# A change to a kernel

A Trainium2 kernel in raw Bass. Each change is traced through the code before it is run; then its result is given, and at the end why.

## The inputs

From the reference program:

~~~python
D_MODEL = 1024
BATCH = 1
SEQ = 512
DEPTH = 1
N_META = 16
POOL_WIDTH = D_MODEL // 2
POOL_WINDOWS = (2, 4, 8, 16)
POOL_GROUP = POOL_WIDTH // len(POOL_WINDOWS)
N_HEADS = 8
HEAD_DIM = 64
ATTN_WIDTH = N_HEADS * HEAD_DIM
Q_BLOCK = 128
RMS_EPS = 1e-6
IN_SIZES = (POOL_WIDTH, POOL_WIDTH, ATTN_WIDTH, ATTN_WIDTH, ATTN_WIDTH, ATTN_WIDTH, N_HEADS, D_MODEL, D_MODEL)
N_IN = 2 * POOL_WIDTH + 4 * ATTN_WIDTH + N_HEADS + 2 * D_MODEL
CHUNK = 64
TOKEN_BLOCK = 128
EPS = 1e-6
SB_HEADS = 8
SB_HEAD_DIM = 64
SB_WIDTH = SB_HEADS * SB_HEAD_DIM
MLA_HEADS = 8
MLA_NOPE_DIM = 64
MLA_ROPE_DIM = 32
MLA_QK_DIM = MLA_NOPE_DIM + MLA_ROPE_DIM
MLA_V_DIM = 64
MLA_Q_RANK = 384
MLA_KV_RANK = 256
MLA_WIDTH = MLA_HEADS * MLA_V_DIM
ROPE_THETA = 10000.0
MIX_WIDTH = SB_WIDTH + MLA_WIDTH
IN_SPLITS = (SB_WIDTH, 2 * SB_WIDTH, 3 * SB_WIDTH,
             3 * SB_WIDTH + MLA_Q_RANK,
             3 * SB_WIDTH + MLA_Q_RANK + MLA_KV_RANK)
PEER_HEADS = 8
PEER_N_KEYS = 128
def setup_inputs(seed=0):
    out = dict(first_inputs(seed))
    for name, value in second_inputs(seed + 1).items():
        if name != "x":
            out[name + "_2"] = value
    return out
def setup_inputs(seed=0):
    import zlib
    import numpy as np
    out = dict(_drawn_inputs(seed))
    spreads = {}
    factors = {'norm_g': 5.179,
     'attn_norm_2': 2.85,
     'cq_norm_2': 5.763,
     'ckv_norm_2': 3.749,
     'q_norm_2': 5.486,
     'k_norm_2': 6.265,
     'sb_out_norm_2': 5.436,
     'mla_out_norm_2': 5.411,
     'ffn_norm_2': 8.0,
     'peer_w_q_2': 5.318,
     'peer_sub_keys_2': 5.292,
     'peer_u_2': 5.856,
     'peer_v_2': 5.298}
    for name, (base, spread) in spreads.items():
        noise = np.random.default_rng([zlib.crc32(name.encode()), seed]).standard_normal(out[name].shape)
        drawn = base * np.exp(spread * noise) if base else spread * noise
        out[name] = __import__('jax').numpy.asarray(drawn.astype(out[name].dtype))
    for name, factor in factors.items():
        out[name] = (out[name] * factor).astype(out[name].dtype)
    return out
~~~

## The kernel

This version passes the check below. Parts that the changes do not touch are left out, as marked.

~~~python
from contextlib import ExitStack
from itertools import chain
import numpy as np
import concourse.bass as bass
from concourse import mybir
ALU = mybir.AluOpType
ACT = mybir.ActivationFunctionType
F32 = mybir.dt.float32
# ... lines 9 to 14 stand in the diff
T = 512
NT = T // P
META = 16
L = META + T
KC = D // P
H = 8
HD = 64
# ... lines 22 to 24 left out
BELOW = -3e38
CQ, CKV, ROPE = 384, 256, 32
LAT = CQ + CKV + ROPE
QK = 96
NK = 128
TOPK = 16
# ... lines 31 to 33 left out
TP2 = float(np.float32(np.round((TWO_PI - TP1) * 2**21) / 2**21))
TP3 = float(np.float32(TWO_PI - TP1 - TP2))
MAGIC = 1.5 * 2**23
G = 2
TG = NT // G
W = TG * P
LG = META + W
SLOTS = 5
SW = 2048
UNITS = 129
# ... lines 44 to 49 stand in the diff
def build(nc, a, out):
    ctx = ExitStack()
    with ctx:
        def sb(name, shape, dt=F32):
            return ctx.enter_context(nc.sbuf_tensor("sb_" + name, shape, dt))
        def sem(name):
            return ctx.enter_context(nc.semaphore(name))
# ... lines 57 to 72 left out
        angle = sb("angle", [P, 2, NT * ROPE // 2])
        posi = sb("posi", [P, NT], I32)
        posf = sb("posf", [P, NT])
        iota = sb("iota", [P, NK])
        utail = sb("utail", [P, CH, META])
        poolw = sb("poolw", [P, CH, P])
        f_w = sb("f_w", [P, KC, H])
        idx = sb("idx", [P, NT, H * TOPK], U32)
# ... lines 81 to 87 stand in the diff
            n = int(np.prod(shape))
            assert at + n <= AW, (at, n, AW)
            v = arena[:, at:at + n]
            if len(shape) == 2:
                v = v.rearrange("p (a b) -> p a b", a=shape[0])
            elif len(shape) == 3:
                v = v.rearrange("p (a b c) -> p a b c", a=shape[0], b=shape[1])
            return v
        at = 0
# ... lines 97 to 107 left out
        kT = cut(first_at, CH, L)
        vtok = cut(first_at + CH * L, NT, T)
        vmeta = cut(first_at + CH * L + NT * T, T)
        assert CH * L + NT * T + T <= at - first_at
# ... lines 112 to 129 stand in the diff
        za = cut(tb + KC * LG + CH * W, CH, W)
        zp = cut(tb + KC * LG + 2 * CH * W, CH, W)
        gates_at = tb + KC * LG + 3 * CH * W
        gate = cut(gates_at, 2, KC, W)
# ... lines 134 to 142 left out
        assert CH * LG + 5 * LG <= 3 * D
# ... lines 144 to 162 left out
        pq = cut(scratch + 8 * T + KC * P, 2, 4, P)
        assert max(scratch + 8 * T + KC * P + 8 * P, rows_at + 4 * H * QK + 2 * H * ROPE) <= layer_end
        early = [cut(layer_end + n * D, D) for n in range(EARLY_BUFS)]
        diag = poolw
# ... lines 167 to 173 stand in the diff
        x2r = cut(tb, TG, D)
        ostage = cut(tb + TG * D, D)
        last_scores = (UNITS - 5) % SLOTS
        gathered = list(early)
# ... lines 178 to 185 left out
        OVER = range(len(gathered), len(gathered) + (HALF * TG * P) // D - TG - 1)
# ... lines 187 to 189 left out
        w_landed = [sem(f"w_landed{i}") for i in range(SLOTS)]
        x_in = sem("x_in"); gain_in = sem("gain_in"); small_in = sem("small_in"); xres_in = sem("xres_in")
        grow_in = sem("grow_in"); consts = sem("consts"); pool_chain = sem("pool_chain")
        dense_done = sem("dense_done"); act_evac = sem("act_evac"); dve_evac = sem("dve_evac")
        act_chain = sem("act_chain"); dve_chain = sem("dve_chain")
        ss_done = sem("ss_done"); norm_rms = sem("norm_rms"); xn_done = sem("xn_done")
        tanh_done = sem("tanh_done"); pooled = sem("pooled"); decay_x = sem("decay_x")
        decay_ln = sem("decay_ln"); decay_done = sem("decay_done")
        s_done = sem("s_done"); max_done = sem("max_done"); exp_done = sem("exp_done")
        norm_done = sem("norm_done"); pT_done = sem("pT_done"); pT_copied = sem("pT_copied")
        pv_done = sem("pv_done"); y_done = sem("y_done"); merged_done = sem("merged_done")
        x1_done = sem("x1_done"); x1_ss = sem("x1_ss"); x1_rms = sem("x1_rms"); xn2_done = sem("xn2_done")
        rope_arg = sem("rope_arg"); trig_done = sem("trig_done")
        lat_ss = sem("lat_ss"); lat_rms = sem("lat_rms"); lat_norm = sem("lat_norm")
        row_sq = sem("row_sq"); rows_squared = sem("rows_squared"); row_rms = sem("row_rms")
        rope_done = sem("rope_done")
        osq_done = sem("osq_done"); og_done = sem("og_done"); oss_done = sem("oss_done")
        oms_done = sem("oms_done"); out_rms = sem("out_rms")
        s2_done = [sem("sb_scores"), sem("ml_scores")]; exp2_done = [sem("sb_exp"), sem("ml_exp")]
        ml_max = sem("ml_max"); ml_norm = sem("ml_norm")
        pT2_done = [sem("sb_pT"), sem("ml_pT")]; pT2_copied = [sem("sb_pT_copied"), sem("ml_pT_copied")]
        pv2_done = sem("pv2_done")
        z_abs = sem("z_abs"); sp_done = sem("sp_done"); zr_done = sem("zr_done")
# ... lines 213 to 219 stand in the diff
        acc_read = sem("acc_read"); out_sent = sem("out_sent")
        rank_ready = sem("rank_ready"); rank_mm = sem("rank_mm"); rank_copied = sem("rank_copied")
        pick_ones = sem("pick_ones"); pick_done = sem("pick_done"); pick_scaled = sem("pick_scaled"); pick_used = sem("pick_used"); spread_done = sem("spread_done")
        d_used = sem("d_used")
        tile_landed = {b: sem(f"tile{b}") for b in RING}
        plan, index = [], {}
        def group(tag, bank, by):
            index[tag] = len(plan)
# ... lines 228 to 233 left out
        def evac_count(tag):
            n = index[tag]
            by = plan[n][1]
            return evac_sem[by], sum(b == by for _, b in plan[:n + 1])
        def wait_evac(eng, tag):
            s, n = evac_count(tag)
            eng.wait_ge(s, n)
        def wait_group(eng, tag):
            eng.wait_ge(dense_done, index[tag] + 1)
        def bank(tag):
            return psum[:, plan[index[tag]][0], :]
        def wait_bank(pe, tag):
            n = index[tag]
            before = [m for m in range(n) if plan[m][0] == plan[n][0]]
            if before:
                by = plan[before[-1]][1]
                pe.wait_ge(evac_sem[by], sum(b == by for _, b in plan[:before[-1] + 1]))
        GATES = [(s, c) for s in range(2) for c in range(KC // 2)]
        before_attention, dense_a, dense_v = {}, {}, {}
        for g in range(G):
# ... lines 254 to 308 left out
            dense_a[g] = sum(b == "A" for _, b in plan)
            dense_v[g] = sum(b == "V" for _, b in plan)
        PREP = [("xT", 0), ("xT", 1), ("q", 0), ("q", 1), ("s", 0), ("q", 2), ("s", 1), ("q", 3), ("s", 2), ("s", 3)]
        NP = len(PREP)
# ... lines 313 to 371 left out
        def scores_of(t):
            if t % TG == 0:
                return sc
            if t < TG:
                return x1.rearrange("p a b -> p (a b)").rearrange("p (a b) -> p a b", b=P)
            return wring[:, last_scores, :].rearrange("p (a b) -> p a b", b=P)
# ... lines 378 to 386 left out
        CHUNKS = NT * H
        def head(kind, k, rows=range(TOPK)):
# ... lines 389 to 399 left out
        def beside_second(b):
            v0 = sum(vector_rows(m) for m in range(b))
            t0 = sum(tensor_rows(m) for m in range(b))
            return BY_VECTOR[v0:v0 + vector_rows(b)] + BY_TENSOR[t0:t0 + tensor_rows(b)]
        WITH_TILES = range(19, 25)
        LATER = [("u", k) for k in range(27, CHUNKS)] + [("v", 19)]
        LAST = range(20, CHUNKS)
        order_of_dmas = [row for k in range(EARLY_CHUNKS) for row in head("u", k)]
        order_of_dmas += [("d", i, 0) for i in range(NK)] + head("u", 16)
# ... lines 409 to 415 left out
        assert GATHERS == len(place) == CHUNKS * TOPK + (CHUNKS - EARLY_CHUNKS) * TOPK + NK
        LATE = EARLY_CHUNKS * TOPK
        ROWS = LATE + NK
# ... lines 419 to 422 left out
        for k in range(EARLY_CHUNKS, CHUNKS):
# ... lines 424 to 442 left out
        for n in range(GATHERS):
            b = buf(n)
            had[n] = seen.get(b)
            way = b, order_of_dmas[n][0] == "d"
            uses[way] = uses.get(way, 0) + 1
            count_of[n] = 16 * uses[way]
            seen[b] = n
        def wait_buffer(eng, n):
            b = buf(n)
            if had[n] is not None:
                kind, k, j = order_of_dmas[had[n]]
                if kind == "u":
                    eng.wait_ge(u_used, TOPK * k + j + 1)
                elif kind == "d":
                    eng.wait_ge(d_used, k + 1)
                else:
                    eng.wait_ge(vector_used if on_vector(k, j) else v_used, v_at[k, j] + 1)
            elif b in KEYS:
                eng.wait_ge(s2_done[0], NA * G)
                eng.wait_ge(s2_done[1], NA * G)
                eng.wait_ge(pv2_done, NA * G)
            elif b in RING:
# ... lines 465 to 473 stand in the diff
            for n, (src, _) in enumerate(units):
                if n >= SLOTS:
                    sp.wait_ge(*units[n - SLOTS][1])
                if n == 2:
# ... lines 478 to 485 left out
            sp.wait_ge(d_used, NK)
# ... lines 487 to 493 left out
        def _(gp):
            count = [0]
            def link(ins):
                count[0] += 1
                ins.then_inc(pool_chain, 1)
                gp.wait_ge(pool_chain, count[0])
# ... lines 500 to 503 left out
            for j in range(ROPE // 2):
                nc.gpsimd.memset(freq[:, j:j + 1], float(INV_FREQ[j]))
# ... lines 506 to 515 left out
            nc.gpsimd.iota(iota[:], [[1, NK]], base=0, channel_multiplier=0,
                           allow_small_or_imprecise_dtypes=True)
            link(nc.gpsimd.memset(masks[0:64, 2, 64:P], NEG))
            gp.sem_inc(consts, 1)
            def column(at, n, src):
                gp.dma_start(gains[:, at:at + n], src.rearrange("(c p) -> p c", p=P),
                             allow_slow_non_contiguous=True).then_inc(small_in, 16)
            gp.dma_start(f_w[:], chunks(w_in[:, F:F + H]), allow_slow_non_contiguous=True).then_inc(small_in, 16)
            gp.dma_start(gains[0:H, 40:41], a["b_forget"].rearrange("a h -> h a"),
                         allow_slow_non_contiguous=True).then_inc(small_in, 16)
            gp.dma_start(poolw[:], a["pool_w"][0].rearrange("g c d -> c g d")).then_inc(small_in, 16)
            column(GP, 4, a["pool_scale"][0])
            gp.dma_start(gain_row[:], a["final_norm_g"].partition_broadcast(P)).then_inc(small_in, 16)
            column(GA2, 8, a["attn_norm_2"][0])
            column(GC, 3, a["cq_norm_2"][0])
            column(GKV, 2, a["ckv_norm_2"][0])
            column(GSB, 4, a["sb_out_norm_2"][0])
            column(GML, 4, a["mla_out_norm_2"][0])
            gp.dma_start(posi[:], a["positions_2"].rearrange("a (t p) -> p (a t)", p=P),
# ... lines 535 to 544 stand in the diff
                table = a["peer_u_2" if kind == "u" else "peer_v_2"][0]
                t, at_ = k // H, (k % H) * TOPK + j
                nc.gpsimd.indirect_dma_start(gathered[buf(n)], None, table,
                                             bass.IndirectOffsetOnAxis(ap=idx[:, t, at_:at_ + 1], axis=0))\
# ... lines 549 to 551 left out
        def _(act):
            done = [0]
            count = [0]
            def link(ins):
                count[0] += 1
                ins.then_inc(act_chain, 1)
                act.wait_ge(act_chain, count[0])
            def freed(ins, tag):
                done[0] += 1
                assert evac_count(tag) == (act_evac, done[0]), tag
# ... lines 562 to 661 left out
            def first_output(g):
                if g:
                    act.wait_ge(x2_sent, 16 * TG)
                    act.wait_ge(p_xn, TG)
                    act.wait_ge(top_done, TG * H)
# ... lines 667 to 751 left out
            def evac_prep(t, n):
                kind, j = PREP[n]
                act.wait_ge(prep_mm, NP * t + n + 1)
                src = prep_ps(t, n).rearrange("p (a b) -> p a b", b=P)
                if kind == "s":
# ... lines 757 to 759 left out
                    elif t == 2:
                        act.wait_ge(top_done, H)
# ... lines 762 to 766 left out
                nc.scalar.copy(dst, src).then_inc(prep_evac, 1)
# ... lines 768 to 851 left out
            def exp_soft(k):
                t, c = divmod(k, H)
                cols = slice(c * TOPK, (c + 1) * TOPK)
                act.wait_ge(soft_in, k + 1)
                nc.scalar.activation(soft[:, t, cols], soft[:, t, cols], ACT.Exp,
                                     accum_out=pstat[:, 0, k:k + 1]).then_inc(soft_exp, 1)
            def gelu(k0, k1):
                t = k0 // H
                act.wait_ge(u_used, k1 * TOPK)
                cols = slice((k0 % H) * TOPK, (k0 % H + k1 - k0) * TOPK)
                nc.scalar.activation(coef[:, t, cols], coef[:, t, cols], ACT.Gelu).then_inc(gelu_done, k1 - k0)
# ... lines 863 to 873 left out
            def diagonals(k):
                t, c = divmod(k, H)
                act.wait_ge(coef_done, k + 1)
                for j in range(TOPK):
# ... lines 878 to 884 left out
                    yield
            def scaled(b):
                t, at_ = divmod(b % BUILDS * PICK, P)
                act.wait_ge(pick_ones, b + 1)
                for n in range(PICK):
                    last = nc.scalar.activation(pick_a[:, b % 2, n, :], pick_a[:, b % 2, n, :], ACT.Copy,
                                                scale=rank_t[:, 2 * TG + t, at_ + n:at_ + n + 1])
                last.then_inc(pick_scaled, 1)
            def spread(b):
                half, q = divmod(b, BUILDS)
                t, at_ = divmod(q * PICK, P)
                act.wait_ge(pick_used, b + 1)
                if half and q == 0:
                    act.wait_ge(d_used, HALF)
                nc.scalar.copy(dense_w[:, :, t, at_:at_ + PICK],
                               psum[:, 4 + b % 2, :].rearrange("p (s i) -> p i s", s=PICK)).then_inc(spread_done, 1)
            act.wait_ge(rank_mm, 1)
            nc.scalar.copy(rank_t[:, 0:2 * TG, :], psum[:, 4, :].rearrange("p (a b) -> p a b", b=P))\
                .then_inc(rank_copied, 1)
            act.wait_ge(rank_mm, 2)
            nc.scalar.copy(rank_t[:, 2 * TG:3 * TG, :], psum[:, 5, 0:TG * P].rearrange("p (a b) -> p a b", b=P))\
# ... lines 906 to 928 left out
            for k in range(24, CHUNKS - 1):
                exp_soft(k)
                gelu(k, k + 1)
            for k in LAST:
                if k == LAST[2]:
                    exp_soft(CHUNKS - 1)
                    gelu(CHUNKS - 1, CHUNKS)
# ... lines 936 to 938 left out
        def _(dve):
            done = [0]
            count = [0]
            def link(ins):
                count[0] += 1
                ins.then_inc(dve_chain, 1)
                dve.wait_ge(dve_chain, count[0])
            def freed(ins, tag):
                done[0] += 1
                assert evac_count(tag) == (dve_evac, done[0]), tag
                ins.then_inc(dve_evac, 1)
            def refine(r, total, n=1):
                rows_, w = r.shape
                t0, t1 = newton[0:rows_, 0, 0:w], newton[0:rows_, 1, 0:w]
                link(nc.vector.scalar_tensor_tensor(t0, total, n * EPS, r, ALU.add, ALU.mult))
                link(nc.vector.scalar_tensor_tensor(t1, t0, -0.5 / n, r, ALU.mult, ALU.mult))
                link(nc.vector.scalar_tensor_tensor(r, t1, 1.5, r, ALU.add, ALU.mult))
            routed = [0] * NT
# ... lines 957 to 1016 stand in the diff
                for j in range(TOPK):
                    n = place["u", k, j]
                    s = c * TOPK + j
                    dve.wait_ge(landed[buf(n)], count_of[n])
                    nc.vector.tensor_tensor_reduce(out=gathered[buf(n)], in0=gathered[buf(n)],
                                                   in1=xn[:, t % TG, :], scale=1.0, scalar=0.0, op0=ALU.mult,
                                                   op1=ALU.add, accum_out=coef[:, t, s:s + 1]).then_inc(u_used, 1)
                    yield
            def weigh(k):
                t, c = divmod(k, H)
                cols = slice(c * TOPK, (c + 1) * TOPK)
# ... lines 1028 to 1030 left out
                nc.vector.scalar_tensor_tensor(coef[:, t, cols], coef[:, t, cols], pstat[:, 1, k:k + 1],
                                               soft[:, t, cols], ALU.mult, ALU.mult).then_inc(coef_done, 1)
            def rows_of_tile(t):
                return x2r[:, t, :] if t < TG else x1[:, t % TG, :]
            def added(k):
                t, c = divmod(k, H)
                for j in range(TOPK):
# ... lines 1038 to 1045 left out
                    nc.vector.scalar_tensor_tensor(rows_of_tile(t), gathered[buf(n)], coef[:, t, s:s + 1],
                                                   rows_of_tile(t), ALU.mult, ALU.add).then_inc(vector_used, 1)
                    yield
            def finish(t):
                if t < TG:
                    dve.wait_ge(d_used, NK)
                    dve.wait_ge(x2_back, 16 * TG)
                else:
                    dve.wait_ge(v_used, sum(not on_vector(k, j) for k in range(EARLY_CHUNKS, H * t + H)
                                            for j in range(TOPK)))
                mine = sum(on_vector(k, j) for k in range(EARLY_CHUNKS, H * t + H) for j in range(TOPK))
                if t >= TG:
                    dve.wait_ge(vector_used, mine)
                if t:
                    dve.wait_ge(out_sent, 16 * t)
                rows_of = rows_of_tile(t)
                nc.vector.tensor_tensor(ostage[:], rows_of, sums_of(t).rearrange("p a b -> p (a b)"),
# ... lines 1063 to 1072 stand in the diff
                    yield from tops_of(H + 2 * k - 2, H + 2 * k - 1)
                    yield from dots(k)
                for k in range(1 + H // 2, 2 * H):
                    yield from dots(k)
                split()
                early_over[0] = True
                yield from tops_of(2 * H, 2 * H + 1)
                while not dense_over[0]:
                    yield
# ... lines 1082 to 1084 left out
                yield from tops_of(18, 19)
                for _ in first_rows:
                    pass
                beside = chain(*[dots(k) for k in U_FIRST])
                for b in range(BUILDS):
                    picks(b)
# ... lines 1091 to 1097 stand in the diff
                        if k == WITH_TILES[0] and j < 8:
                            next(pieces, None)
                        yield
                    weigh(k - LAG)
                for _ in pieces:
                    yield
                beside = chain(dots(25), added(SHARED), dots(26))
                for b in range(BUILDS):
                    picks(BUILDS + b)
                    for _ in range(vector_rows(b)):
# ... lines 1108 to 1114 stand in the diff
                        for _ in dots(k):
                            next(pieces, None)
                            yield
                        while k_w <= k - LAG:
                            weigh(k_w)
                            k_w += 1
                    else:
                        yield from added(k)
                for _ in pieces:
                    yield
                weigh(CHUNKS - 2)
                for k in LAST:
                    yield from added(k)
                    if k == LAST[2]:
                        weigh(CHUNKS - 1)
                    if k in (25, 26, 27):
                        finish(k - 25)
# ... lines 1132 to 1137 stand in the diff
                nc.vector.tensor_copy(rank[:], rank_u[:]).then_inc(rank_ready, 1)
            def picks(b):
                half, q = divmod(b, BUILDS)
                t, at_ = divmod(q * PICK, P)
# ... lines 1142 to 1145 left out
                first_, second_ = [rank_t[:, n * TG + t, at_:at_ + PICK].unsqueeze(2) for n in range(2)]
                nc.vector.tensor_tensor(pick_a[:, b % 2], first_.to_broadcast([P, PICK, HALF]),
                                        iota[:, HALF * half:HALF * (half + 1)].unsqueeze(1)
                                        .to_broadcast([P, PICK, HALF]), ALU.is_equal).then_inc(pick_ones, 1)
                nc.vector.tensor_tensor(pick_j[b % 2], second_.to_broadcast([P, PICK, NK]),
                                        iota[:].unsqueeze(1).to_broadcast([P, PICK, NK]), ALU.is_equal)\
# ... lines 1152 to 1168 left out
            def first_dense(g):
                dve.wait_ge(gain_in, 16)
                for c in (1, 3):
                    wait_group(dve, f"hT{g}{c}")
                    freed(nc.vector.tensor_tensor(hT[:, 2 * c:2 * c + 2, META:LG],
                                                  bank(f"hT{g}{c}").rearrange("p (a b) -> p a b", a=2),
                                                  gains[:, GN + 2 * c:GN + 2 * c + 2].unsqueeze(2)
                                                  .to_broadcast([P, 2, W]), ALU.mult), f"hT{g}{c}")
                if g == 0:
                    wait_group(dve, "hTm")
                    freed(nc.vector.tensor_tensor(hT[:, :, 0:META],
                                                  bank("hTm")[:, 0:P].rearrange("p (c m) -> p c m", c=KC),
                                                  gains[:, GN:GN + KC].unsqueeze(2).to_broadcast([P, KC, META]),
                                                  ALU.mult), "hTm")
                for c in range(2):
# ... lines 1184 to 1186 left out
                    freed(nc.vector.scalar_tensor_tensor(z, z, 1.0, bank(f"zp{g}{c}"), ALU.add, ALU.mult), f"zp{g}{c}")
# ... lines 1188 to 1193 left out
                freed(nc.vector.tensor_scalar(lf[0:H, 0, lo:LG], bank(f"f{g}")[0:H, 0:LG - lo], gains[0:H, 40:41], None,
                                              ALU.add), f"f{g}")
# ... lines 1196 to 1202 left out
                for c in range(CH):
                    src, left = uT[:, c, :], 0
                    for s in range(c + 1):
# ... lines 1206 to 1208 left out
                        link(nc.vector.tensor_tensor(dst[:, left:LG], src[:, left:LG], src[:, left - step:LG - step],
                                                     ALU.add))
                        src = dst
                    link(nc.vector.scalar_tensor_tensor(uT[:, c, META:LG], src[:, META:LG], 1.0 / (2 << c),
                                                        uT[:, c, META:LG], ALU.mult, ALU.subtract))
# ... lines 1214 to 1218 left out
                if g == 0:
                    nc.vector.tensor_tensor_scan(negc[:, 0:LG], lf[0:H, 1, :], lf[0:H, 0, :], 0.0, ALU.add,
                                                 ALU.subtract).then_inc(decay_done, 1)
# ... lines 1222 to 1224 left out
                else:
                    nc.vector.tensor_tensor_scan(negc[:, LG:L], lf[0:H, 1, META:LG], lf[0:H, 0, META:LG],
                                                 negc[:, LG - 1:LG], ALU.add, ALU.subtract).then_inc(decay_done, 1)
# ... lines 1228 to 1241 left out
            def first_attention(g):
# ... lines 1243 to 1249 left out
                def gated(n):
                    i, h = ATT[n]
                    dve.wait_ge(pv_done, n + 1)
                    cols = za[:, h // 2, (i % TG) * P:(i % TG + 1) * P]
                    nc.vector.tensor_tensor(cols, psum[:, 6, 0:P], cols, ALU.mult).then_inc(y_done, 1)
# ... lines 1255 to 1274 left out
            def first_output(g):
                for c in range(4):
# ... lines 1277 to 1285 left out
                    nc.vector.tensor_tensor(z[0], z[0], z[1], ALU.add).then_inc(merged_done, 1)
# ... lines 1287 to 1400 left out
            def second_attention(g):
# ... lines 1402 to 1410 left out
                def mean_squares(i):
                    dve.wait_ge(oss_done, CH * (i + 1))
                    nc.vector.tensor_reduce(stat[:, 80:82], psum[:, 6, 2 * P:2 * P + 2 * CH]
                                            .rearrange("p (a b) -> p a b", a=2), AX, ALU.add).then_inc(oms_done, 1)
                def combine(i, n):
# ... lines 1416 to 1422 left out
                    cols = x1[:, i % TG, 512 * e:512 * e + 512]
                    nc.vector.scalar_tensor_tensor(cols, psum[:, wo_bank(i, n), :], stat[:, 82 + kind:83 + kind],
                                                   cols, ALU.mult, ALU.add).then_inc(x2_added, 1)
# ... lines 1426 to 1438 left out
                for p in range(first, end):
# ... lines 1440 to 1454 left out
                    nc.vector.tensor_tensor(Pb2[:, 0, 0:w], z, suffix[:, 0:w], ALU.subtract).then_inc(zr_done, 1)
# ... lines 1456 to 1507 left out
        def _(pe):
# ... lines 1509 to 1512 left out
            def first_dense(g):
                if g == 0:
                    pe.wait_ge(consts, 1)
                else:
# ... lines 1517 to 1520 left out
                    pe.wait_ge(prep_evac, NP * TG * g)
# ... lines 1522 to 1597 left out
            def first_attention(g):
                first, end = NA * g, NA * g + NA
                for by in "AV":
                    pe.wait_ge(evac_sem[by], sum(b == by for _, b in plan[:before_attention[g]]))
# ... lines 1602 to 1779 left out
            def second_attention(g):
                first, end = NA * g, NA * g + NA
                def scores2(p):
# ... lines 1783 to 1787 left out
                    for kind in range(2):
# ... lines 1789 to 1791 left out
                        for part in range(i // TG + 1):
                            ks = (sk[part][lo:lo + HD, h // 2, :], mk[part][0:QK, h, :])[kind]
# ... lines 1794 to 1828 left out
                def project(i, n):
# ... lines 1830 to 1833 left out
                    elif n == 0:
                        pe.wait_ge(x2_added, 4 * i)
                        pe.wait_ge(prep_evac, NP * i)
# ... lines 1837 to 1847 left out
                def prepare(t, n):
                    kind, j = PREP[n]
                    base = NP * t
                    if t % TG < TG - 1:
                        if n:
                            pe.wait_ge(prep_evac, base + n)
                        else:
                            pe.wait_ge(x2_added, 4 * t + 4)
                    elif n >= 4:
                        pe.wait_ge(prep_evac, base + n - 3)
# ... lines 1858 to 1866 left out
                    elif kind == "q":
                        pe.wait_ge(prep_evac, base + 2)
# ... lines 1869 to 1874 left out
                    else:
                        pe.wait_ge(prep_evac, base + PREP.index(("q", j)) + 1)
                        for c in range(4):
                            h, half = divmod(4 * j + c, 2)
# ... lines 1879 to 1932 left out
            def dense(i):
                if i % HALF == 0:
                    pe.wait_ge(spread_done, BUILDS * (i // HALF + 1))
                if i == 0:
                    pe.wait_ge(prep_evac, NP * NT)
# ... lines 1938 to 1998 left out
~~~

## The check

Each version is built for the chip and then run in the instruction-level simulator with its race detector on. The run must end, and the outputs must be finite and agree with the reference within bounds. A version can fail by a data race, a semaphore race, a deadlock, NaN or inf, wrong values, a read of memory that it has not written, or a refusal by the build. The simulator fills memory that was never written with NaN and refuses most reads of bytes that still belong to an earlier tile.

## Change 1, to the kernel above

~~~diff
--- before.py
+++ after.py
@@ -9,6 +9,7 @@
 BF16 = mybir.dt.bfloat16
 U32 = mybir.dt.uint32
 I32 = mybir.dt.int32
+U16 = mybir.dt.uint16
 AX = mybir.AxisListType.X
 P = 128
 D = 1024
@@ -44,6 +45,9 @@
 EARLY_BUFS = 6
 EARLY_CHUNKS = 16
 LAG = 2
+EDGE = TOPK // 2
+SUMS = TOPK + (TOPK - 1) * EDGE
+ROUTES = 5
 HALF = NK // 2
 PICK = 8
 BUILDS = TG * P // PICK
@@ -81,7 +85,7 @@
         soft = sb("soft", [P, NT, H * TOPK])
         coef = sb("coef", [P, NT, H * TOPK])
         wring = sb("wring", [P, SLOTS, SW])
-        AW = nc.sbuf_bytes_remaining // 4 - 16
+        AW = nc.sbuf_bytes_remaining // 4
         arena = sb("arena", [P, AW])
         psum = ctx.enter_context(nc.psum_tensor("ps", [P, 8, 512], F32))
         def cut(at, *shape):
@@ -112,18 +116,20 @@
         skT_at = at
         skT = cut(at, 2 * H, P); at += 2 * H * P
         sc = cut(at, 2 * H, P); at += 2 * H * P
-        spare2 = cut(at, 2, P); at += 2 * P
-        cand = cut(at, 256)
-        cand2 = cut(at + 256, 256)
-        onehot = cut(at, 2, TOPK, TOPK); at += 512
-        tops = cut(at, 2, TOPK); at += 2 * TOPK
-        best = cut(at, TOPK); at += TOPK
-        topif = cut(at, 2, TOPK); at += 2 * TOPK
-        posf2 = cut(at, 2, TOPK); at += 2 * TOPK
-        idxf = cut(at, 3, TOPK); at += 3 * TOPK
-        topi = cut(at, 2, TOPK).bitcast(U32); at += 2 * TOPK
-        posn = cut(at, TOPK).bitcast(U32); at += TOPK
-        posab = cut(at, 2, TOPK).bitcast(U32); at += 2 * TOPK
+        spare2 = cut(at, 2, P)
+        cand2 = cut(at, 2, SUMS); at += 2 * SUMS
+        cand = cut(at, 2, SUMS); at += 2 * SUMS
+        onehot = cut(at, 2 * TOPK, TOPK); at += 2 * TOPK * TOPK
+        tops = cut(at, 4, TOPK); at += 4 * TOPK
+        best = cut(at, 2, TOPK); at += 2 * TOPK
+        topif = angle[:, 0, :].rearrange("p (a b) -> p a b", a=4)
+        posf2 = angle[:, 1, :].rearrange("p (a b) -> p a b", a=2)
+        digits = cut(at, 2, 2, TOPK); at += 4 * TOPK
+        idxf = cut(at, 2, 2, TOPK)
+        wide = cut(at, 2 * TOPK); at += 4 * TOPK
+        topi = cut(at, ROUTES, 2 * TOPK).bitcast(U16); at += ROUTES * 2 * TOPK
+        posn = cut(at, TOPK).bitcast(U16); at += TOPK
+        posab = cut(at, ROUTES, 2 * TOPK).bitcast(U16); at += ROUTES * 2 * TOPK
         tb = at
         hT = cut(tb, KC, LG)
         qT = cut(tb + KC * LG, CH, W)
@@ -167,7 +173,7 @@
         dense_w = cut(tb, HALF, TG, P)
         after = tb + HALF * TG * P
         pick_a = cut(after, 2, PICK, HALF)
-        rank_t = cut(after + 2 * PICK * HALF, 3 * TG, P)
+        rank_t = cut(skT_at + 2 * PICK * P, 3 * TG, P)
         pick_j = [cut(skT_at + n * PICK * P, PICK, P) for n in range(2)]
         rank = cut(after, 2, TG * H * TOPK)
         rank_u = cut(after + 2 * TG * H * TOPK, 2, TG * H * TOPK).bitcast(U32)
@@ -213,7 +219,7 @@
         wo_done = sem("wo_done"); x2_added = sem("x2_added"); x2_sent = sem("x2_sent"); x2_back = sem("x2_back")
         p_ss = sem("p_ss"); p_rms = sem("p_rms"); p_xn = sem("p_xn"); prep_mm = sem("prep_mm")
         prep_evac = sem("prep_evac"); soft_in = sem("soft_in"); soft_exp = sem("soft_exp")
-        idx_ready = sem("idx_ready"); top_done = sem("top_done")
+        idx_ready = sem("idx_ready"); top_done = sem("top_done"); places_done = sem("places_done")
         landed = [sem(f"gathered{i}") for i in range(NB)]
         u_used = sem("u_used"); v_used = sem("v_used"); vector_used = sem("vector_used"); gelu_done = sem("gelu_done")
         coef_done = sem("coef_done"); diag_done = sem("diag_done");
@@ -465,9 +471,12 @@
                 eng.wait_ge(prep_mm, NP * NT)
             elif b in SCORES:
                 eng.wait_ge(prep_mm, NP * NT)
-                eng.wait_ge(idx_ready, CHUNKS)
+                eng.wait_ge(top_done, CHUNKS)
             elif b in OVER:
                 eng.wait_ge(d_used, NK)
+        INDICES_AT = {0: (0, 1, 2, 3), 2: (4,), 3: (5,), 4: (6,), 5: (7,), 16: (8,), 18: (9,), 20: (10,), 21: (11, 12),
+                      23: (13, 14), 29: (15,)}
+        assert sum(INDICES_AT.values(), ()) == tuple(range(CHUNKS // 2))
         block = ctx.enter_context(nc.Block())
         @block.sync
         def _(sp):
@@ -535,10 +544,40 @@
                          allow_slow_non_contiguous=True).then_inc(small_in, 16)
             gp.dma_start(qk_gain[:, 0, :], a["q_norm_2"][0].partition_broadcast(P)).then_inc(small_in, 16)
             gp.dma_start(qk_gain[:, 1, :], a["k_norm_2"][0].partition_broadcast(P)).then_inc(small_in, 16)
+            def indices(m):
+                t, c = divmod(2 * m, H)
+                gp.wait_ge(places_done, m + 1)
+                nc.gpsimd.tensor_copy(topif.rearrange("p a b -> p (a b)"), topi[:, m % ROUTES, :])
+                link(nc.gpsimd.tensor_copy(posf2.rearrange("p a b -> p (a b)"), posab[:, m % ROUTES, :]))
+                block_, column_ = [posf2[:, n, :].rearrange("p (h r) -> p h r", h=2) for n in range(2)]
+                nc.gpsimd.tensor_scalar(digits[:, :, 0, :], block_, 1.0, 0.0, ALU.subtract, ALU.max)
+                link(nc.gpsimd.tensor_scalar(wide[:], posf2[:, 0, :], 1.0, float(EDGE), ALU.is_equal, ALU.mult))
+                link(nc.gpsimd.tensor_tensor(digits[:, :, 1, :], wide.rearrange("p (h r) -> p h r", h=2), column_,
+                                             ALU.add))
+                for h in range(2):
+                    link(nc.gpsimd.tensor_tensor(onehot[:], digits[:, h].rearrange("p a r -> p (a r)").unsqueeze(2)
+                                                 .to_broadcast([P, 2 * TOPK, TOPK]),
+                                                 iota[:, 0:TOPK].unsqueeze(1).to_broadcast([P, 2 * TOPK, TOPK]),
+                                                 ALU.subtract))
+                    link(nc.gpsimd.tensor_scalar(onehot[:], onehot[:], 0.0, None, ALU.is_equal))
+                    hot = onehot.rearrange("p (a r) b -> p a r b", a=2)
+                    link(nc.gpsimd.tensor_tensor(hot, hot, topif[:, 2 * h:2 * h + 2, :].unsqueeze(2)
+                                                 .to_broadcast([P, 2, TOPK, TOPK]), ALU.mult))
+                    for n in (8, 4, 2):
+                        link(nc.gpsimd.tensor_tensor(onehot[:, :, 0:n], onehot[:, :, 0:n], onehot[:, :, n:2 * n], ALU.add))
+                    link(nc.gpsimd.tensor_tensor(idxf[:, h].rearrange("p a r -> p (a r)").unsqueeze(2), onehot[:, :, 0:1],
+                                                 onehot[:, :, 1:2], ALU.add))
+                link(nc.gpsimd.tensor_scalar(idxf[:, :, 0, :], idxf[:, :, 0, :], float(NK), None, ALU.mult))
+                link(nc.gpsimd.tensor_tensor(idxf[:, :, 0, :], idxf[:, :, 0, :], idxf[:, :, 1, :], ALU.add))
+                nc.gpsimd.tensor_copy(idx[:, t, c * TOPK:(c + 2) * TOPK].rearrange("p (h r) -> p h r", h=2),
+                                      idxf[:, :, 0, :]).then_inc(idx_ready, 2)
             for n in range(GATHERS):
                 kind, k, j = order_of_dmas[n]
                 if kind == "d":
                     continue
+                if kind == "u" and j == 0:
+                    for m in INDICES_AT.get(k, ()):
+                        indices(m)
                 if kind == "u" and j == 0:
                     gp.wait_ge(idx_ready, k + 1)
                 wait_buffer(gp, n)
@@ -957,60 +996,69 @@
             dense_over = [False]
             early_over = [False]
             topped = [0]
-            def prep_top(k):
-                t, h = divmod(k, H)
-                dve.wait_ge(prep_evac, NP * t + PREP.index(("s", h // 2)) + 1)
-                scores = [scores_of(t)[:, 2 * h + half, :] for half in range(2)]
-                for half in range(2):
-                    last = nc.vector.max(tops[:, half, 0:8], scores[half])
+            def prep_pair(m):
+                t, j = divmod(m, H // 2)
+                dve.wait_ge(prep_evac, NP * t + PREP.index(("s", j)) + 1)
+                if m >= ROUTES:
+                    dve.wait_ge(idx_ready, 2 * (m - ROUTES) + 2)
+                scores = [scores_of(t)[:, 4 * j + q, :] for q in range(4)]
+                ti = topi[:, m % ROUTES, :].rearrange("p (a b) -> p a b", a=4)
+                pn = posn.rearrange("p (a b) -> p a b", a=2)
+                for q in range(4):
+                    last = nc.vector.max(tops[:, q, 0:8], scores[q])
                 link(last)
-                for half in range(2):
-                    nc.vector.max_index(topi[:, half, 0:8], tops[:, half, 0:8], scores[half])
+                yield
+                for q in range(4):
+                    nc.vector.max_index(ti[:, q, 0:8], tops[:, q, 0:8], scores[q])
                 yield
                 for half in range(2):
-                    last = nc.vector.match_replace(spare2[:, half, :], tops[:, half, 0:8], scores[half], BELOW)
-                last.then_inc(top_done, 1)
-                dve.wait_ge(top_done, k + 1)
-                for half in range(2):
-                    last = nc.vector.max(tops[:, half, 8:16], spare2[:, half, :])
+                    for q in range(2):
+                        last = nc.vector.match_replace(spare2[:, q, :], tops[:, 2 * half + q, 0:8],
+                                                       scores[2 * half + q], BELOW)
+                    if half:
+                        last.then_inc(top_done, 2)
+                        dve.wait_ge(top_done, 2 * m + 2)
+                    else:
+                        link(last)
+                    for q in range(2):
+                        last = nc.vector.max(tops[:, 2 * half + q, 8:16], spare2[:, q, :])
+                    link(last)
+                    yield
+                    for q in range(2):
+                        last = nc.vector.max_index(ti[:, 2 * half + q, 8:16], tops[:, 2 * half + q, 8:16],
+                                                   spare2[:, q, :])
+                    link(last)
+                pairs_ = tops.rearrange("p (h c) b -> p h c b", c=2)
+                nc.vector.tensor_tensor(cand[:, :, 0:TOPK], pairs_[:, :, 0, 0:1].to_broadcast([P, 2, TOPK]),
+                                        pairs_[:, :, 1, :], ALU.add)
+                link(nc.vector.tensor_tensor(cand[:, :, TOPK:SUMS].rearrange("p h (a b) -> p h a b", b=EDGE),
+                                             pairs_[:, :, 0, 1:TOPK].unsqueeze(3).to_broadcast([P, 2, TOPK - 1, EDGE]),
+                                             pairs_[:, :, 1, 0:EDGE].unsqueeze(2)
+                                             .to_broadcast([P, 2, TOPK - 1, EDGE]), ALU.add))
+                yield
+                for h in range(2):
+                    last = nc.vector.max(best[:, h, 0:8], cand[:, h, :])
+                link(last)
+                for h in range(2):
+                    nc.vector.max_index(pn[:, h, 0:8], best[:, h, 0:8], cand[:, h, :])
+                yield
+                for h in range(2):
+                    last = nc.vector.match_replace(cand2[:, h, :], best[:, h, 0:8], cand[:, h, :], BELOW)
+                link(last)
+                for h in range(2):
+                    last = nc.vector.max(best[:, h, 8:16], cand2[:, h, :])
                 link(last)
                 yield
-                link(nc.vector.tensor_tensor(cand.rearrange("p (a b) -> p a b", a=TOPK),
-                                             tops[:, 0, :].unsqueeze(2).to_broadcast([P, TOPK, TOPK]),
-                                             tops[:, 1, :].unsqueeze(1).to_broadcast([P, TOPK, TOPK]), ALU.add))
-                link(nc.vector.max(best[:, 0:8], cand))
-                for half in range(2):
-                    nc.vector.max_index(topi[:, half, 8:16], tops[:, half, 8:16], spare2[:, half, :])
-                yield
-                nc.vector.max_index(posn[:, 0:8], best[:, 0:8], cand)
-                link(nc.vector.match_replace(cand2, best[:, 0:8], cand, BELOW))
-                link(nc.vector.max(best[:, 8:16], cand2))
-                yield
-                nc.vector.tensor_copy(topif[:], topi[:])
-                link(nc.vector.max_index(posn[:, 8:16], best[:, 8:16], cand2))
-                cols = slice(h * TOPK, (h + 1) * TOPK)
-                nc.vector.tensor_tensor(soft[:, t, cols], best[:], best[:, 0:1].to_broadcast([P, TOPK]),
-                                        ALU.subtract).then_inc(soft_in, 1)
-                nc.vector.tensor_scalar(posab[:, 0, :], posn[:], 4, None, ALU.logical_shift_right)
-                link(nc.vector.tensor_scalar(posab[:, 1, :], posn[:], TOPK - 1, None, ALU.bitwise_and))
-                link(nc.vector.tensor_copy(posf2[:], posab[:]))
-                yield
-                for half in range(2):
-                    last = nc.vector.tensor_tensor(onehot[:, half], posf2[:, half, :].unsqueeze(2)
-                                                   .to_broadcast([P, TOPK, TOPK]),
-                                                   iota[:, 0:TOPK].unsqueeze(1).to_broadcast([P, TOPK, TOPK]), ALU.is_equal)
+                for h in range(2):
+                    last = nc.vector.max_index(pn[:, h, 8:16], best[:, h, 8:16], cand2[:, h, :])
                 link(last)
-                for half in range(2):
-                    last = nc.vector.tensor_tensor(onehot[:, half], onehot[:, half], topif[:, half, :].unsqueeze(1)
-                                                   .to_broadcast([P, TOPK, TOPK]), ALU.mult)
-                link(last)
-                yield
-                link(nc.vector.tensor_reduce(idxf[:, 0:2, :].rearrange("p a b -> p (a b)"),
-                                             onehot.rearrange("p a b c -> p (a b) c"), AX, ALU.add))
-                link(nc.vector.scalar_tensor_tensor(idxf[:, 2, :], idxf[:, 0, :], float(NK), idxf[:, 1, :], ALU.mult,
-                                                    ALU.add))
-                nc.vector.tensor_copy(idx[:, t, cols], idxf[:, 2, :]).then_inc(idx_ready, 1)
-                topped[0] += 1
+                cols = soft[:, t, 2 * j * TOPK:(2 * j + 2) * TOPK].rearrange("p (h r) -> p h r", h=2)
+                nc.vector.tensor_tensor(cols, best[:], best[:, :, 0:1].to_broadcast([P, 2, TOPK]),
+                                        ALU.subtract).then_inc(soft_in, 2)
+                ab = posab[:, m % ROUTES, :].rearrange("p (a b) -> p a b", a=2)
+                nc.vector.tensor_scalar(ab[:, 0, :], posn[:], 3, None, ALU.logical_shift_right)
+                nc.vector.tensor_scalar(ab[:, 1, :], posn[:], EDGE - 1, None, ALU.bitwise_and).then_inc(places_done, 1)
+                topped[0] += 2
                 yield
             def dots(k):
                 t, c = divmod(k, H)
@@ -1063,10 +1111,10 @@
                                         ALU.add).then_inc(acc_read, 1)
             def experts():
                 def tops_of(*ks):
-                    for k in ks:
-                        while k % H >= routed[k // H]:
+                    for k in ks[::2]:
+                        while k % H + 1 >= routed[k // H]:
                             yield
-                        yield from prep_top(k)
+                        yield from prep_pair(k // 2)
                 yield from tops_of(*range(H))
                 yield from dots(0)
                 for k in range(1, 1 + H // 2):
@@ -1091,7 +1139,7 @@
                     if b == 1:
                         weigh(V_FIRST)
                     next(beside)
-                pieces = tops_of(*range(20, 29))
+                pieces = tops_of(*range(20, 30))
                 for k in WITH_TILES:
                     for j, _ in enumerate(dots(k)):
                         next(pieces, None)
@@ -1108,7 +1156,7 @@
                         next(beside)
                 for _ in beside:
                     pass
-                pieces = tops_of(*range(29, CHUNKS))
+                pieces = tops_of(*range(30, CHUNKS))
                 k_w = 23
                 for kind, k in LATER:
                     if kind == "u":
@@ -1132,6 +1180,7 @@
                 finish(NT - 1)
             def split():
                 dve.wait_ge(u_used, LATE)
+                dve.wait_ge(idx_ready, EARLY_CHUNKS)
                 both = idx[:, 0:TG, :].rearrange("p a b -> p (a b)")
                 nc.vector.tensor_scalar(rank_u[:, 0, :], both, 7, None, ALU.logical_shift_right)
                 link(nc.vector.tensor_scalar(rank_u[:, 1, :], both, NK - 1, None, ALU.bitwise_and))
~~~

### Trace

1. The hunks in order.
- U16 is added. EDGE = 8, SUMS = 16 + 15·8 = 136, ROUTES = 5.
- AW loses its 16-word reserve.
- The scratch buffers change: cand2 overlays spare2, topif and posf2 move into angle, topi and posab become five-slot U16 rings, and wide overlays idxf.
- rank_t moves from `after + 2 * PICK * HALF` to `skT_at + 2 * PICK * P`.
- The semaphore places_done is new.
- The SCORES buffers wait on top_done instead of idx_ready. INDICES_AT is a schedule for gpsimd.
- `indices(m)` on gpsimd turns places into idx.
- prep_top becomes prep_pair. tops_of steps by two. The ranges become 20..29 and 30..31. split waits for idx_ready 16.

2. Is the reduced candidate set enough? A top-16 sum at ranks (a, b) needs (a+1)(b+1) ≤ 16, so a ≥ 1 gives b ≤ 7. Row 0 keeps 16 columns and rows 1..15 keep 8. Decode: p = 5 gives block 0, digit 0, column 5. p = 13 gives block 1, max(0,0) = 0, column 5 + 8 = 13. p = 16 gives block 2, row 1, column 0. p = 135 gives block 16, row 15, column 7. The decode is right.

3. Shapes. topi is [P,5,32] words, hence [P,5,64] U16, viewed as 4 × 16. posn is 16 words, so 32 U16, viewed as 2 × 16. posab is 64 U16 per slot, viewed as 2 × 32. angle[:, 0, :] holds 4·16 = 64 floats, viewed as 4 × 16, and posf2 is 2 × 32. All counts match. The shift and the mask on U16 are exact, since raw-bit mode zero-extends uint16. gpsimd touches SBUF only.

4. One-hot. digits holds [h, a, r], and digits[:, h] flattens to 32 rows of 16. Subtracting iota and comparing with 0 selects one entry. Multiplying by topif[2h + a] keeps the key index, and the folds 8, 4, 2 and the last add sum 16 entries. idxf[:, h] becomes [a, r]; a = 0 times 128 plus a = 1 gives the index. idxf overlays wide, but wide's last read is linked before the first idxf write. The values are right.

5. Ring reuse. Pair m ≥ 5 waits `idx_ready, 2 * (m - ROUTES) + 2`, so pair 5 waits for 2, which is indices(0). indices ends with an increment of 2. gpsimd makes 0..3 at chunk 0, and pair 5 comes before dots(2), so indices(5) at chunk 3 is reachable. Pair 8 waits for 8, met at chunk 0. Pair 13 waits for indices(8), made at chunk 16. Pair 15 waits for indices(10), made at chunk 20. Pair 8's places are awaited at u16, and split needs only indices 0..7. No cycle shows.

6. The later pairs. A pair yields eight times. In WITH_TILES the first chunk advances 16 + 8 = 24 steps, so pairs 10, 11 and 12 finish during dots(19). Chunks 20 and 21 need 10, 11 and 12; chunk 23 needs 13 and 14, two more pairs over dots(20). Pair 15 runs beside dots(27), before u29. This holds.

7. spare2 against cand2. The two share 272 words. The last spare2 max_index is linked before cand is formed, and cand2 is written later. onehot no longer overlays cand, so the two engines keep apart. The next pair rewrites tops only after the linked add that reads it last; best is read by the soft subtract, and max writes it behind the next pair's links.

8. angle. Its readers stand in left-out lines. Whether group 1 reads it after indices(0) cannot be seen.

9. Space. The old scratch was 256 + 512 + 240 = 1008 words. The new one is 272 + 272 + 512 + 64 + 32 + 64 + 64 + 160 + 16 + 160 = 1616, so 608 more. The total below AW cannot be formed from the printed lines.

10. rank_t in its new place. skT takes 2·H·P = 2048 words and sc follows directly. `skT_at + 2 * PICK * P` is skT_at + 2048, exactly sc's first word. rank_t is 6 × 128, so it covers rows 0..5 of sc. Does anything still read those rows?

11. scores_of(t) returns sc for t % TG == 0, so for tile 2, chunks 16..23. Pair 8 reads rows 0..3, pair 9 rows 4..7, pairs 10 and 11 rows 8..15. The last two lie outside rank_t; pairs 8 and 9 lie inside it.

12. Who writes rank_t, and after what? ACT: `act.wait_ge(rank_mm, 1)` then the copy to rows 0..3, and `act.wait_ge(rank_mm, 2)` then the copy to rows 4 and 5. No wait on top_done stands between. PE raises rank_mm from rank, which DVE releases with `rank_ready` at the end of split.

13. DVE's order is `split()`, then `yield from tops_of(2 * H, 2 * H + 1)`, then the wait for dense_over, then left-out lines, then `yield from tops_of(18, 19)`. So rank_ready comes before both pairs' reads. It proves nothing about pair 8 or pair 9.

14. Could another chain order them? PE and ACT reach this code after the tile-3 preparation, which needs DVE's dense work; pair 8 may be interleaved ahead of that, so pair 8 may be covered. Pair 9 is issued only after dense_over, behind all dense DVE work, so tile-3 signals do not cover it. The second rank_mm delivers the per-row scale that scaled reads at `2 * TG + t`, which looks like the early coef. Their weigh calls are not printed; the left-out lines just before pair 9 are the natural place, and those would again precede pair 9. A wait on top_done 20 in PE's left-out lines would close this, but the diff adds none and the old rank_t address did not need one.

15. SCORES buffers wait `top_done, CHUNKS`; they lie in `wring`, where `scores_of` puts tile 3's scores. The last scaled(b) on ACT reads row 5 of rank_t, while pair 15's top_done comes from DVE after its last picks. ACT's read and that gather share no words, so no wait between them is needed.

16. Forecast. The arithmetic and the semaphore counts hold. The likeliest first fault is ACT's copy into rank_t over sc rows 4 and 5 (or 0..3) while DVE's max, max_index and match_replace for pair 9 (or 8) still read those scores, with no printed wait between them. The race detector would name it before wrong values are compared. The doubt left is a covering wait in the left-out PE or ACT lines; space and angle rank lower.

Verdict before the run: it fails with a data race (chance of passing: 35 in 100).

### Result

The version failed with a data race.

~~~text
RaceCondition: Single-core race (core 0)
WRITE(sb_arena) without proper synchronization with prior op READ(sb_arena) which is DVE instruction #1590, but this WRITE is only synchronized with DVE instructions through #1553.
Prior Instruction I-9485 : DVE MatchReplace out=[dt.float32@sb_arena_set+18432:[[37872, 128], [1, 128]]] in=[dt.float32@sb_arena_set+19488:[[37872, 128], [1, 8]], dt.float32@sb_arena_set+16896:[[37872, 128], [1, 128]]] imm_value=-3e+38 
Current Instruction I-5842 : ACT TensorCopy wait:S[rank_mm]>=2 out=[dt.float32@sb_arena_set+16896:[[37872, 128], [1, 256]]] in=[dt.float32@ps_set+2560:[[4096, 128], [1, 256]]]  update:S[rank_copied]++1
~~~

## Trying a fix

Steps 10 to 14 found it: 16896 is `sc` row 4, read by pair 9's `MatchReplace`, DVE #1590; ACT's `rank_mm` 2 copy knows DVE only through #1553. A `top_done` wait for 20 is missing there; the first copy, earlier on ACT, raised nothing.

~~~diff
--- before.py
+++ after.py
@@ -942,4 +942,5 @@
                 .then_inc(rank_copied, 1)
             act.wait_ge(rank_mm, 2)
+            act.wait_ge(top_done, TG * H + 4)
             nc.scalar.copy(rank_t[:, 2 * TG:3 * TG, :], psum[:, 5, 0:TG * P].rearrange("p (a b) -> p a b", b=P))\
                 .then_inc(rank_copied, 1)
~~~

Pair 9 raises `top_done` to 20 on its last `match_replace` of the scores, behind all its other reads of them, so the copy now follows them. Pair 9 needs only tile 2's `prep_evac` and `idx_ready` 10, and `picks` comes after it, so no cycle shows in print. Left-out DVE lines before pair 9 that need later ACT work would deadlock. Later races on `rank_t` or `angle` may still be hidden; both seem less likely than a pass. Chance of passing: 82 in 100.

The patched version passed the check.

The passing run bears the cause out: with the wait on `top_done` for 20, rows 4 and 5 are written after pair 9's reads of the scores. The patch cures the fault; it was not run on a chip. It gives up the overlap of that copy with those reads and keeps the whole change. Holding PE back before it raises `rank_mm` to 2 might be another place, but PE's lines there are left out and it was not tried.

## Why change 1 failed

The rule is in the message: a write on one engine needs synchronization with another engine's earlier read of the same bytes. Before the change `rank_t` stood at `after + 2 * PICK * HALF`, past `pick_a` and off `sc`, so ACT's copies needed no `top_done`. A chip could meet the fault too: the Trainium skill's page "Trainium Architecture — The Big Picture" says that engines run in parallel and synchronize only through semaphores, so ACT could overwrite scores before DVE selects from them.

The trace in hindsight. Steps 10 to 14 decided it, and step 16 named the instruction, the rows and the pair's `match_replace`. One number is false: step 7 says "The two share 272 words"; `spare2` is `cut(at, 2, P)`, 256 words, so 256 of `cand2`'s 272 are shared. Its conclusion on order does not depend on that. Step 11's "pairs 8 and 9 lie inside it" is only half true of pair 9: of its rows 4 to 7, rows 6 and 7 lie outside `rank_t`, which ends with row 5. The reported read is of row 4, so this does not change the finding.

Step 14 partly guessed at unprinted PE, ACT and weigh lines; the result settles that nothing there covers the reported read. The patched version adds no wait to the copy into rows 0 to 3 and passed, so pair 8 is ordered before it already. No second fault showed either, with `rank_t` still on `sc`. Steps 8 and 9 rested on unseen lines; the patched version keeps `topif` and `posf2` in `angle` and the same layout, and it passed.

To carry over. When a scratch buffer is moved in a shared arena, compute its first and last word, find every view over those words, and check that each read or write through another buffer's view is ordered before the new buffer's first write of the words they share or after its last use of them, in each round of use where the two take turns. Between two engines that order needs a semaphore wait that is met only after the access that comes first.
